# A change to a kernel

A Trainium2 kernel in raw Bass. Each change is traced through the code before it is run; then its result is given, and at the end why.

## The inputs

From the reference program:

~~~python
D_MODEL = 1024
BATCH = 1
SEQ = 1024
DEPTH = 1
N_META = 16
GRID_W = 64
BRANCH_W = D_MODEL // 2
D_MIX = 3 * BRANCH_W
NORM_EPS = 1e-6
NA_HD = 64
NA_HEADS = BRANCH_W // NA_HD
WIN_R = 8
WIN_C = 16
GLA_HEADS = 4
GLA_DV = BRANCH_W // GLA_HEADS
GLA_DK = GLA_DV // 2
GLA_KW = GLA_HEADS * GLA_DK
GLA_LR = 16
GLA_NORMALIZER = 16.0
GLA_CHUNK = 64
GLA_NORM_EPS = 1e-5
RW_N = 64
RW_HEADS = BRANCH_W // RW_N
RW_W_LORA = 64
RW_A_LORA = 64
RW_V_LORA = 32
RW_GN_EPS = 64e-5
CONV_W = 3
NA_COLS = 4 * BRANCH_W
GLA_COLS = 2 * GLA_KW + 2 * BRANCH_W + 2 * GLA_LR
RW_SHIFT_COLS = 3 * BRANCH_W + 2 * RW_W_LORA + 2 * RW_A_LORA
RW_COLS = RW_SHIFT_COLS + BRANCH_W
P_IN = NA_COLS + GLA_COLS + RW_COLS
_first_inputs = first_inputs
_narrow_inputs = first_inputs
DEPTH_2 = 2
N_MIXERS = 2
HEAD_DIM = 64
N_Q_HEADS = D_MODEL // HEAD_DIM
N_KV_HEADS = N_Q_HEADS // 4
GQA_GROUP = N_Q_HEADS // N_KV_HEADS
WINDOW = 128
BLOCK = 128
ROT_DIM = HEAD_DIM // 4
ROPE_THETA = 500000.0
def setup_inputs(seed=0):
    out = dict(first_inputs(seed))
    for name, value in second_inputs(seed + 1).items():
        if name != "x":
            out[name + "_2"] = value
    return out
def setup_inputs(seed=0):
    import zlib
    import numpy as np
    out = dict(_drawn_inputs(seed))
    spreads = {}
    factors = {'attn_sink_2': 64.0, 'lru_b_rgate_2': 55.421, 'lru_b_igate_2': 33.595}
    for name, (base, spread) in spreads.items():
        noise = np.random.default_rng([zlib.crc32(name.encode()), seed]).standard_normal(out[name].shape)
        drawn = base * np.exp(spread * noise) if base else spread * noise
        out[name] = __import__('jax').numpy.asarray(drawn.astype(out[name].dtype))
    for name, factor in factors.items():
        out[name] = (out[name] * factor).astype(out[name].dtype)
    return out
~~~

## The kernel

This version passes the check below. Parts that the changes do not touch are left out, as marked.

~~~python
from contextlib import ExitStack, contextmanager
import numpy as np
import concourse.bass as bass
from concourse import mybir
F32 = mybir.dt.float32
I32 = mybir.dt.int32
U32 = mybir.dt.uint32
ALU = mybir.AluOpType
ACT = mybir.ActivationFunctionType
AX = mybir.AxisListType
P = 128
D = 1024
KD = D // P
SEQ = 1024
META = 16
CH = 64
X0 = CH
M0 = X0 - META
COLS = X0 + SEQ
NT = SEQ // P
NC = SEQ // CH
SPANS = [(M0, 5 * CH + META), (6 * CH, 6 * CH), (12 * CH, 5 * CH)]
SEQ_SPANS = [(X0, 512), (X0 + 512, 512)]
HALVES = [(0, 512), (512, 512)]
BW = 512
NA_COLS, GLA_COLS = 4 * BW, 3 * BW + 32
RW0 = NA_COLS + GLA_COLS
HALF = (slice(0, 64), slice(64, 128))
WIN_R, WIN_C = 8, 16
RPB_R, RPB_C = 2 * WIN_R - 1, 2 * WIN_C - 1
RPB_PAD = CH
NEG = -1e30
RB = 4
DECAY = float(np.exp(-0.5))
ALPHA = 4 ** 0.25
LN_EPS = 1e-5
NE, FF, CAP = 16, 1024, 128
# ... lines 38 to 42 left out
        self.sem, self.n = sem, 0
    def up(self, by=1):
        self.n += by
        return self.sem, by
    def now(self):
        return self.sem, self.n
# ... lines 49 to 59 left out
    def sb(self, name, shape, dt=F32):
        return self.own(name, shape, dt)
    def sem(self, name):
        t = Tally(self.ctx.enter_context(self.nc.semaphore(f"{name}_{self.number}")))
        self.tallies.append(t)
        return t
# ... lines 66 to 68 left out
        for first in [n for n in numbers if n - 1 not in numbers]:
# ... lines 70 to 79 left out
        st = Stage(k, sb, ctx)
# ... lines 81 to 83 left out
    gp, done = k.nc.gpsimd, k.constants_done
# ... lines 85 to 92 left out
        gp.affine_select(out=ap, in_=ap, compare_op=ALU.is_ge, fill=0.0, base=base, pattern=[[col, cols]],
                         channel_multiplier=part).then_inc(*done.up())
# ... lines 95 to 116 left out
        g_in, zeroed = st.sem("norm_g_in"), st.sem("hnT_zeroed")
        squared, meaned, rooted, inverted = st.sem("squared"), st.sem("meaned"), st.sem("rooted"), st.sem("inverted")
        scaled, turned, stored = st.sem("scaled"), st.sem("turned"), st.sem("hnT_stored")
        n = NT + 1
        rows = [P] * NT + [META]
        col = [slice(X0 + t * P, X0 + (t + 1) * P) for t in range(NT)] + [slice(M0, X0)]
        src = [io["x"][0, t * P:(t + 1) * P, :] for t in range(NT)] + [io["meta"]]
        def sync(sp):
            sp.dma_start(gcol[:, :], io["norm_g_cols"]).then_inc(*g_in.up(16))
            for i in range(n):
                if i >= 4:
                    sp.wait_ge(turned.sem, i - 3)
                sp.dma_start(xt[i % 4][0:rows[i], :], src[i]).then_inc(*x_in[i % 4].up(16))
        def gpsimd(gp):
            gp.memset(hnT[:, :, 0:M0], 0.0).then_inc(*zeroed.up())
# ... lines 132 to 181 left out
def project(pe, ps, w, src, spans, banks, out_rows=P):
    for j, (col, n) in enumerate(spans):
        for d in range(KD):
            m = pe.matmul(ps[banks + j][0:out_rows, 0:n], w[:, d, 0:out_rows], src[:, d, col:col + n], start=d == 0,
                          stop=d == KD - 1)
        yield m
# ... lines 188 to 190 left out
def loop(st, n):
    st.restart()
    with st.nc.Fori(0, n) as i:
        yield i
        st.restart()
def attention_branch(k, c, ps, io, hnT, mix, sb):
    nc = k.nc
    with stage(k, sb) as st:
        NP, NR = BW // P, SEQ // CH
        wb = [st.sb(f"w_block{i}", [P, KD, P]) for i in range(4)]
        qT, kT, vT = st.sb("na_q", [P, COLS]), st.sb("na_k", [P, COLS]), st.sb("na_v", [P, COLS])
        gate = st.sb("na_gate", [P, SEQ])
        vt, vm = st.sb("na_v_tiles", [P, NC, P]), st.sb("na_v_meta", [META, P])
        bias = st.sb("na_bias", [P, NP * RPB_R, CH])
# ... lines 205 to 208 left out
        w3 = w_blocks(io["w_in"][0])
        g = st.sem("na_setup")
        bias_in = st.sem("na_bias_in")
        w_in = [st.sem(f"na_w_in{i}") for i in range(4)]
        projected, copied, sig, gated = st.sem("projected"), st.sem("qkv_copied"), st.sem("gate_sigmoid"), st.sem("gated")
# ... lines 214 to 216 left out
        pv, oscaled, oturned, outed = st.sem("pv"), st.sem("o_scaled"), st.sem("o_turned"), st.sem("outed")
        mix_out = st.sem("mix_out")
# ... lines 219 to 253 left out
        def sync(sp, p):
            for j in range(4):
                sp.dma_start(wb[j][:, :, :], w3[:, :, bass.ds(p * P + j * BW, P)]).then_inc(*w_in[j].up(16))
            sp.wait_ge(outed.sem, 2 * NR)
            sp.dma_start(mix[p], oT[:, :]).then_inc(*mix_out.up(16))
            sp.wait_ge(mix_out.sem, 16)
# ... lines 260 to 391 left out
    for d, at in ((0, 0), (1, CH - 1)):
# ... lines 393 to 397 left out
    back = slice(COLS - 1, X0 - 1, -1)
# ... lines 399 to 410 left out
        wb = [st.sb(f"w_block{i}", [P, KD, P]) for i in range(4)]
# ... lines 412 to 414 left out
        up, upb, upp = st.sb("gla_up", [16, 2, 2 * P]), st.sb("gla_up_bias", [P, 2, 2]), st.sb("gla_up_pair", [16, 2, P])
        ng = st.sb("gla_norm", [P, 1])
        gate, o = st.sb("gla_gate", [P, 2, SEQ]), st.sb("gla_out", [P, 2, SEQ])
        lw, cum, tmp, qe, ke = ([st.sb(f"gla_{n}{d}", [P, COLS]) for d in range(2)]
                                for n in ("log_decay", "sums", "tmp", "qe", "ke"))
        dec = [st.sb(f"gla_dec{d}", [P, NC + 1]) for d in range(2)]
        q2, k2, vc, kt, vt, at, ds = ([st.sb(f"gla_{n}{d}", [P, RB, P]) for d in range(2)]
                                      for n in ("q2", "k2", "vc", "kt", "vt", "at", "ds"))
        S = [st.sb(f"gla_state{d}", [P, RB + 1, P]) for d in range(2)]
        w3, base = w_blocks(io["w_in"][0]), NA_COLS
        both = lambda name: [st.sem(f"{name}{d}") for d in range(2)]
        g, small_in = st.sem("gla_setup"), st.sem("gla_small_in")
        w_in = [st.sem(f"gla_w_in{i}") for i in range(4)]
        projected, copied = st.sem("projected"), st.sem("copied")
        paired, ranked, biased = st.sem("up_paired"), both("low_rank"), both("biased")
        lowered, logged, zeroed, logsig, summed = both("lowered"), both("logged"), both("zeroed"), both("log_sigmoid"), both("summed")
        grown, ended, state0, scaled = both("grown"), both("ended"), both("state_zeroed"), st.sem("scaled")
# ... lines 432 to 434 left out
        squared, totalled, meaned, rooted, chain, normed = (both(n) for n in (
            "squared", "totalled", "meaned", "rooted", "norm_chain", "normed"))
        mix_out = st.sem("mix_out")
# ... lines 438 to 463 left out
        def sync(sp, p):
            for j, cols in enumerate((bass.ds(p * P + base, P), bass.ds(p * P + base + 256, P),
                                      bass.ds(p * 256 + base + BW, P), bass.ds(p * 256 + base + BW + P, P))):
                sp.dma_start(wb[j][:, :, :], w3[:, :, cols]).then_inc(*w_in[j].up(16))
            for j, cols in enumerate((bass.ds(p * 256 + base + 2 * BW, P), bass.ds(p * 256 + base + 2 * BW + P, P))):
                sp.wait_ge(projected.sem, 3 * (j + 1))
                sp.dma_start(wb[j][:, :, :], w3[:, :, cols]).then_inc(*w_in[j].up(16))
# ... lines 471 to 551 left out
        def gpsimd(gp, p):
            for d in range(2):
                gp.wait_ge(logged[d].sem, 2)
                gp.memset(lw[d][:, 0:M0], 0.0).then_inc(*zeroed[d].up())
                gp.memset(S[d][:, 0, :], 0.0).then_inc(*state0[d].up())
            gp.memset(o[:, :, :], 0.0).then_inc(*ozero.up())
# ... lines 558 to 683 left out
def rwkv_branch(k, c, ps, io, hnT, mix, sb):
    nc = k.nc
    with stage(k, sb) as st:
        wb = [st.sb(f"w_block{i}", [P, KD, P]) for i in range(3)]
# ... lines 688 to 691 left out
        kt, bt, at, rt = ([full(f"{n}{d}") for d in range(2)] for n in ("kt", "bt", "at", "rt"))
        gate, bonus, y = full("gate", SEQ), full("bonus", SEQ), kx
# ... lines 694 to 706 left out
        S = [st.sb(f"rw_state{d}", [P, P]) for d in range(2)]
        w3 = w_blocks(io["w_in"][0])
        both = lambda name: [st.sem(f"{name}{d}") for d in range(2)]
        g, small_in, small_done = st.sem("rw_setup"), st.sem("rw_small_in"), st.sem("rw_small_done")
        w_in = [st.sem(f"rw_w_in{i}") for i in range(3)]
        projected, copied, mixed_in = st.sem("projected"), st.sem("raw_copied"), st.sem("convolved")
        paired, ranked, lora = st.sem("up_paired"), st.sem("low_rank"), st.sem("lora")
        zeroed, state0, yzero = both("zeroed"), both("state_zeroed"), st.sem("y_zeroed")
        summed, before, grown, ended, alpha_k = (both(n) for n in ("summed", "before", "grown", "ended", "alpha_k"))
        squared, totalled, rooted, vv = st.sem("squared"), st.sem("totalled"), st.sem("rooted"), st.sem("prepared")
# ... lines 717 to 719 left out
        turned, turn_copied, sq, sq_copied, sqt, sqt_copied = (both(n) for n in (
            "turned", "turn_copied", "power", "power_copied", "power_T", "power_T_copied"))
# ... lines 722 to 726 left out
        mix_out = st.sem("mix_out")
# ... lines 728 to 756 left out
        def copy_raw(ac, raw, banks, first):
            for j, (col, n) in enumerate(SPANS):
                ac.wait_ge(projected.sem, 3 * first + j + 1)
                ac.activation(raw[:, 1 + col:1 + col + n], ps[banks + j][:, 0:n], ACT.Copy).then_inc(*copied.up())
# ... lines 761 to 778 left out
        def sync(sp, p):
            for i, j in enumerate((1, 0, 2)):
                sp.dma_start(wb[i][:, :, :], w3[:, :, bass.ds(p * P + RW0 + j * BW, P)]).then_inc(*w_in[i].up(16))
            sp.wait_ge(projected.sem, 3)
            sp.dma_start(wb[0][:, :, :], w3[:, :, bass.ds(p * P + RW0 + 3 * BW + 2 * P, P)]).then_inc(*w_in[0].up(16))
        def gpsimd(gp, p):
            for d in range(2):
                gp.memset(S[d][:, :], 0.0).then_inc(*state0[d].up())
                gp.memset(temps[d][2][:, 0:M0], 0.0).then_inc(*zeroed[d].up())
            gp.wait_ge(vv.sem, 16)
            gp.memset(y[:, 0:SEQ], 0.0).then_inc(*yzero.up())
# ... lines 790 to 1099 left out
        def norm_vector(ve, p):
# ... lines 1101 to 1108 left out
            for i in range(2):
                s, tmp = slice(512 * i, 512 * i + 512), temps[i][0][:, 0:512]
# ... lines 1111 to 1113 left out
                ve.scalar_tensor_tensor(y[:, s], y[:, s], col("ln_g"), tmp, ALU.mult, ALU.mult).then_inc(*n_chain[i].up())
                ve.wait_ge(*n_chain[i].now())
                ve.scalar_tensor_tensor(y[:, s], y[:, s], col("ln_b"), bonus[:, s], ALU.add, ALU.add).then_inc(*n_chain[i].up())
# ... lines 1117 to 1143 left out
def load_out_project(sp, src, blocks, w, wt, xt, src_in, w_in, taken, beside=lambda t: None):
# ... lines 1145 to 1170 left out
def block_one_out(k, ps, io, mix, X, sb):
    nc = k.nc
    with stage(k, sb) as st:
        blocks = 12
# ... lines 1175 to 1179 left out
        src_in, w_in = [st.sem(f"mix_in{i}") for i in range(4)], [st.sem(f"out_w_in{i}") for i in range(6)]
        g_in, h_in, used, taken = st.sem("final_g_in"), [st.sem(f"h_in{i}") for i in range(4)], st.sem("multiplied"), st.sem("added")
        squared, meaned, rooted, inverted, scaled = (st.sem(n) for n in (
            "squared", "meaned", "rooted", "inverted", "scaled"))
        def sync(sp):
            def x_tile(t):
                sp.dma_start(xin[t % 4][:, :], io["x"][0, t * P:(t + 1) * P, :]).then_inc(*h_in[t % 4].up(16))
            sp.dma_start(g[:, :], io["final_norm_g"].partition_broadcast(P)).then_inc(*g_in.up(16))
            load_out_project(sp, mix, blocks, io["w_out"][0], wt, xt, src_in, w_in, taken, x_tile)
        def tensor(pe):
            out_products(pe, ps, blocks, wt, xt, src_in, w_in, used, taken)
        def vector(ve):
            ve.wait_ge(g_in.sem, 16)
            for t in range(NT):
                ve.wait_ge(used.sem, t + 1)
                ve.wait_ge(h_in[t % 4].sem, 16 * (t // 4 + 1))
                if t:
                    ve.wait_ge(squared.sem, t)
                    ve.wait_ge(scaled.sem, t)
                for h in range(2):
                    s = slice(512 * h, 512 * h + 512)
                    ve.tensor_tensor(y[:, s], ps[2 * (t % 4) + h][:, :], xin[t % 4][:, s], ALU.add).then_inc(*taken.up())
                ve.wait_ge(squared.sem, t + 1)
                ve.tensor_scalar(stat[:, 0:1], stat[:, 0:1], 1.0 / D, 1e-6, ALU.mult, ALU.add).then_inc(*meaned.up())
                ve.wait_ge(rooted.sem, t + 1)
                ve.reciprocal(stat[:, 1:2], stat[:, 0:1]).then_inc(*inverted.up())
                ve.wait_ge(inverted.sem, t + 1)
                ve.scalar_tensor_tensor(X[:, t, :], y[:, :], stat[:, 1:2], g[:, :], ALU.mult, ALU.mult).then_inc(*scaled.up())
        def scalar(ac):
            for t in range(NT):
                ac.wait_ge(taken.sem, 2 * (t + 1))
                if t:
                    ac.wait_ge(inverted.sem, t)
                ac.activation(dump[:, :], y[:, :], ACT.Square, accum_out=stat[:, 0:1]).then_inc(*squared.up())
                ac.wait_ge(meaned.sem, t + 1)
                ac.activation(stat[:, 0:1], stat[:, 0:1], ACT.Sqrt).then_inc(*rooted.up())
        sync(nc.sync)
        tensor(nc.tensor)
        vector(nc.vector)
# ... lines 1219 to 1224 stand in the diff
        y, dump, g, b = st.sb("y_tile", [P, D]), st.sb("squares", [P, D]), st.sb("ln_g", [P, D]), st.sb("ln_b", [P, D])
        stat = st.sb("ln_stats", [P, 6])
        src_in, w_in = [st.sem(f"mix_in{i}") for i in range(4)], [st.sem(f"out_w_in{i}") for i in range(4)]
        ln_in, used, taken, totalled, meaned = (st.sem(n) for n in ("ln_in", "multiplied", "added", "totalled", "meaned"))
        squared, varied, rooted, inverted, shifted, normed, scaled, stored = (st.sem(n) for n in (
            "squared", "varied", "rooted", "inverted", "shifted", "normed", "scaled", "stored"))
        def sync(sp):
            sp.dma_start(g[:, :], io["ln_mix_g_2"][layer].partition_broadcast(P)).then_inc(*ln_in.up(16))
            sp.dma_start(b[:, :], io["ln_mix_b_2"][layer].partition_broadcast(P)).then_inc(*ln_in.up(16))
            load_out_project(sp, mix, blocks, w, wt, xt, src_in, w_in, taken)
        def gpsimd(gp):
            gp.wait_ge(ln_in.sem, 32)
            for t in range(NT):
                gp.wait_ge(scaled.sem, t + 1)
                gp.tensor_tensor(X[:, t, :], y[:, :], b[:, :], ALU.add).then_inc(*stored.up())
        def tensor(pe):
            out_products(pe, ps, blocks, wt, xt, src_in, w_in, used, taken)
        def vector(ve):
            ve.wait_ge(ln_in.sem, 32)
            for t in range(NT):
# ... lines 1245 to 1247 left out
                for h in range(2):
                    s = slice(512 * h, 512 * h + 512)
                    ve.scalar_tensor_tensor(y[:, s], X[:, t, s], ALPHA, ps[2 * (t % 4) + h][:, :], ALU.mult, ALU.add,
                                            accum_out=stat[:, 3 + h:4 + h]).then_inc(*taken.up())
# ... lines 1252 to 1263 left out
        def scalar(ac):
            for t in range(NT):
                ac.wait_ge(meaned.sem, t + 1)
                ac.activation(dump[:, :], y[:, :], ACT.Square, bias=stat[:, 0:1],
                              accum_out=stat[:, 1:2]).then_inc(*squared.up())
# ... lines 1269 to 1293 left out
    def scalar(ac):
        for i in range(0, 2 * NT, 2):
            ac.wait_ge(turned.sem, i + 1)
            ac.activation(*part(i), ACT.Copy).then_inc(*even.up())
    def vector(ve):
        for i in range(1, 2 * NT, 2):
            ve.wait_ge(turned.sem, i + 1)
            ve.tensor_copy(*part(i)).then_inc(*odd.up())
# ... lines 1302 to 1304 left out
def windowed_attention(k, c, ps, io, X, mix, sb):
    nc = k.nc
    with stage(k, sb) as st:
        HQ, HK, HD = 16, 4, 64
        BAND = 3 * P
        xT = st.sb("xT", [P, KD, SEQ])
        wb = [st.sb(f"w_block{i}", [P, KD, P]) for i in range(3)]
# ... lines 1312 to 1315 left out
        raw, tmp, oT = st.sb("a_raw", [P, SEQ]), st.sb("a_tmp", [P, SEQ]), st.sb("ao", [P, 2, SEQ])
# ... lines 1317 to 1319 left out
        w3 = w_blocks(io["attn_w_qkv_2"][0])
        g, small_in, wv_in = st.sem("a_setup"), st.sem("a_small_in"), st.sem("a_wv_in")
        w_in = [st.sem(f"a_w_in{i}") for i in range(3)]
        vmade, vtaken, projected, raw_copied, turned, sined, cosined, rotated = (st.sem(n) for n in (
            "v_made", "v_taken", "projected", "raw_copied", "rot_turned", "sined", "cosined", "rotated"))
        v_grouped, scored, chain, maxed, exped, normed, p_turned, p_copied, pv, o_taken = (st.sem(n) for n in (
            "v_grouped", "scored", "chain", "maxed", "exped", "normed", "p_turned", "p_copied", "pv", "o_taken"))
        mix_out = st.sem("mix_out")
# ... lines 1328 to 1365 left out
        def sync(sp, i):
            for half in HALF:
                sp.dma_start(wb[0][:, :, half], w3[:, :, bass.ds(i * HD + HQ * HD, HD)]).then_inc(*w_in[0].up(16))
            for x in range(2):
                sp.dma_start(wb[1 + x][:, :, :], w3[:, :, bass.ds(i * 2 * P + x * P, P)]).then_inc(*w_in[1 + x].up(16))
            sp.wait_ge(o_taken.sem, n)
            sp.dma_start(mix[bass.ds(2 * i, 2), :, :].rearrange("x p t -> p x t"), oT[:, :, :]).then_inc(*mix_out.up(16))
            sp.wait_ge(mix_out.sem, 16)
        def gpsimd(gp, i):
            for b in range(3):
                for j, (col, m) in enumerate(HALVES):
                    s = slice(col, col + m)
                    gp.wait_ge(raw_copied.sem, 2 * b + j + 1)
                    gp.tensor_tensor(outs(b, s), raw[:, s], cos[:, s], ALU.mult).then_inc(*cosined.up())
            gp.tensor_copy(vg[:, :, :], vt[:, :, bass.ds(i * HD, HD)]).then_inc(*v_grouped.up())
# ... lines 1381 to 1419 left out
        def scalar(ac, i):
# ... lines 1421 to 1428 left out
            for k in range(n + 2):
                if k < n:
                    u = items[k][0]
                    ac.wait_ge(maxed.sem, k + 1)
                    for h in range(2):
                        ac.activation(s_sb[u][:, h, :], s_sb[u][:, h, :], ACT.Exp, bias=stat[u][:, 1, h:h + 1],
                                      accum_out=stat[u][:, 3, h:h + 1]).then_inc(*exped.up())
# ... lines 1436 to 1445 left out
        def vector(ve, i):
# ... lines 1447 to 1454 left out
            for k in range(n + 1):
# ... lines 1456 to 1471 left out
                if k >= 1:
# ... lines 1473 to 1478 left out
                    for h in range(2):
                        ve.tensor_scalar(s_sb[u][:, h, :], s_sb[u][:, h, :], stat[u][:, 4, h:h + 1], None,
                                         ALU.mult).then_inc(*normed.up())
        setup_gpsimd(nc.gpsimd)
        setup_sync(nc.sync)
        transpose_x(nc, c, ps, X, xT, st)
        setup_tensor(nc.tensor)
        setup_scalar(nc.scalar)
        with loop(st, HK) as i:
            sync(nc.sync, i)
            gpsimd(nc.gpsimd, i)
            tensor(nc.tensor, i)
            scalar(nc.scalar, i)
            vector(nc.vector, i)
# ... lines 1493 to 1515 stand in the diff
                         (bg[:, 0].rearrange("p a b -> p (a b)"), "lru_b_rgate_2"),
                         (bg[:, 1].rearrange("p a b -> p (a b)"), "lru_b_igate_2"),
# ... lines 1518 to 1527 stand in the diff
            ve.wait_ge(small_in.sem, 80)
            ve.scalar_tensor_tensor(e, L, -1.0, L, ALU.mult, ALU.min).then_inc(*series.up())
            ve.wait_ge(grown.sem, 1)
            ve.tensor_scalar(s, e, 2.0, None, ALU.add).then_inc(*series.up())
            ve.wait_ge(*series.now())
            ve.reciprocal(s, s).then_inc(*series.up())
            ve.wait_ge(*series.now())
            ve.tensor_tensor(s, s, e, ALU.mult).then_inc(*series.up())
            ve.wait_ge(*series.now())
# ... lines 1537 to 1545 stand in the diff
            ve.wait_ge(*series.now())
# ... lines 1547 to 1676 stand in the diff
        x_rows, y_rows = rows
        ring = st.sb("ring", [P, SLABS, 2, HALF_FF])
        spare = [st.sb(f"m_spare{i}", [P, KD, P]) for i in range(4)]
        xg, xs, hs = st.sb("m_picked", [P, D]), st.sb("m_picked_T", [P, D]), st.sb("m_hidden_T", [P, FF])
        hid, ys, wr = st.sb("m_hidden", [P, FF]), st.sb("m_ys", [P, D]), st.sb("m_router", [P, KD, NE])
        affT, top = st.sb("m_aff", [NE, SEQ]), st.sb("m_top", [NE, CAP])
        at, atf = st.sb("m_top_at", [NE, CAP], U32), st.sb("m_top_at_float", [NE, CAP])
        gates, tokens = st.sb("m_gates", [P, NE]), st.sb("m_tokens", [P, NE], I32)
        stat, aff = [st.sb(f"m_st{i}", [P, 6]) for i in range(NT)], [st.sb(f"m_aff_tile{i}", [P, NE]) for i in range(4)]
        landed = [st.sem(f"slab_landed{i}") for i in range(SLABS)]
# ... lines 1687 to 1690 left out
        gathered, scattered = k.swaps[layer]
# ... lines 1692 to 1694 left out
        ln_in, y_in = st.sem("ln_in"), [st.sem(f"y_in{t}") for t in range(NT)]
        total, mean, squared, varied, rooted, flipped, shifted, normed, scaled, stored, out_done = (st.sem(n) for n in (
            "total", "mean", "squared", "varied", "rooted", "flipped", "shifted", "normed", "scaled", "stored", "out_done"))
# ... lines 1698 to 1704 left out
        def sync(sp):
            sp.dma_start(wr[:, :, :], io["moe_w_router_2"][layer].rearrange("(k p) e -> p k e",
                                                                           p=P)).then_inc(*router_in.up(16))
            for e in range(NE):
                for i in range(SLABS):
                    if e:
                        sp.wait_ge(used.sem, SLABS * (e - 1) + i + 1)
                    sp.dma_start(ring[:, i, :, :], slab(e, i)).then_inc(*landed[i].up(16))
# ... lines 1713 to 1783 left out
        def scalar(ac):
            for dst in rows:
                ac.dma_start(dst.rearrange("(t p) d -> p t d", p=P), X[:, :, :]).then_inc(*rows_out.up(16))
            for k in range(NT + 1):
# ... lines 1788 to 1792 left out
                if k >= 1:
                    u = (k - 1) % 4
                    ac.wait_ge(maxed.sem, 2 * k)
                    ac.activation(aff[u][:, :], ps[2 * u][:, 0:NE], ACT.Exp, bias=stat[u][:, 1:2],
                                  accum_out=stat[u][:, 2:3]).then_inc(*exped.up())
# ... lines 1798 to 1973 left out
        ps = [ctx.enter_context(nc.psum_tensor(f"bank{i}", [P, 512], F32)) for i in range(8)]
# ... lines 1975 to 2019 left out
def kernel(**inputs):
# ... lines 2021 to 2024 left out
    io = {name: nc.dram_tensor(f"in_{name}", a.shape, mybir.dt.from_np(a.dtype), kind="ExternalInput").ap()
          for name, a in arrays.items()}
    out = nc.dram_tensor("out", (1, SEQ, D), F32, kind="ExternalOutput").ap()
    mix = nc.dram_tensor("mix", (12, P, SEQ), F32, kind="Internal").ap()
# ... lines 2029 to 2031 left out
~~~

## The check

Each version is built for the chip and then run in the instruction-level simulator with its race detector on. The run must end, and the outputs must be finite and agree with the reference within bounds. A version can fail by a data race, a semaphore race, a deadlock, NaN or inf, wrong values, a read of memory that it has not written, or a refusal by the build. The simulator fills memory that was never written with NaN and refuses most reads of bytes that still belong to an earlier tile. The race detector takes semaphore waits and drains, with what follows from them, as order. Queue order serves between TensorE's matmuls and transposes, except in the row-tile case below; on another engine it does not order a compute instruction's write after an earlier compute instruction's read, whatever the distance. It also counts as data races, when nothing orders them, two engines on one PSUM bank and 32-partition quadrant, reads included; two matmuls from different row tiles of one tiling mode into one bank and quadrant; and two Pool instructions in which different Q7 cores both read or both write the same 16 partitions, the cores being counted from each operand's start partition. A wait on an engine's compute instruction covers its earlier compute instructions. Most reads of SBUF or PSUM bytes last written under another tensor's name are refused, padding included.

## Change 1, to the kernel above

~~~diff
--- before.py
+++ after.py
@@ -1219,6 +1219,8 @@
         scalar(nc.scalar)
 def mixer_out(k, ps, io, mix, blocks, w, layer, X, sb):
     nc = k.nc
+    if layer == 1:
+        return
     with stage(k, sb) as st:
         wt = st.sb("out_w", [P, blocks, D])
         xt = [st.sb(f"out_in{i}", [P, blocks, P]) for i in range(4)]
@@ -1493,23 +1495,32 @@
 def lru(k, c, ps, io, X, mix, sb):
     nc = k.nc
     with stage(k, sb) as st:
-        BLK = 256
-        xT = st.sb("xT", [P, KD, SEQ])
-        wb = [st.sb(f"w_block{i}", [P, KD, P]) for i in range(4)]
-        gate, raw, xc = st.sb("l_gate", [P, 2, SEQ]), st.sb("l_raw", [P, SEQ + 3]), st.sb("l_xc", [P, 2, SEQ])
-        rr, ii, aa, uu, hh = ([st.sb(f"l_{n}{u}", [P, SEQ]) for u in range(4)] for n in ("r", "i", "a", "u", "h"))
+        BLK, N = 256, 4
+        xT, gT = st.sb("xT", [P, KD, SEQ]), st.sb("l_gT", [P, KD, SEQ])
+        wb = [st.sb(f"w_block{i}", [P, KD, P]) for i in range(3)]
         wg = st.sb("l_wg", [P, 2, 2, 2, BLK])
+        raw, xc = st.sb("l_raw", [P, 2, SEQ + 3]), st.sb("l_xc", [P, 2, SEQ])
+        rr, ii, aa = ([st.sb(f"l_{n}{u}", [P, SEQ]) for u in range(4)] for n in "ria")
+        sq = st.sb("l_sq", [P, SEQ])
         cw, cb, bg, lam = st.sb("l_cw", [P, 4, 8]), st.sb("l_cb", [P, 8]), st.sb("l_bg", [P, 2, 2, 8]), st.sb("l_lam", [P, 2, 8])
         sm = [st.sb(f"l_sm{i}", [P, 2, 8]) for i in range(4)]
+        lst, eps = [st.sb(f"ln_stats{i}", [P, 7]) for i in range(2)], st.sb("ln_eps", [P, 1])
+        wide = lambda t: t.rearrange("p k c -> p (k c)")
+        y, ln_g = [wide(wb[0][:, :, :]), wide(wb[1][:, :, :])], wide(wb[2][:, :, :])
+        ln_b = wg[:, :, :, :, :].rearrange("p a b c f -> p (a b c f)")[:, 0:D]
+        wo = xT
         w3 = w_blocks(io["lru_w_in_2"][0])
         small_in, zeroed, series, grown = st.sem("l_small_in"), st.sem("l_zeroed"), st.sem("l_series"), st.sem("l_series_exp")
-        w_in, wg_in = [st.sem(f"l_w_in{i}") for i in range(4)], st.sem("l_wg_in")
+        w_in, wg_in, wo_in, ln_in = [st.sem(f"l_w_in{i}") for i in range(3)], st.sem("l_wg_in"), st.sem("l_wo_in"), st.sem("ln_in")
         projected, raw_copied, convolved, gated_in, gates = (st.sem(n) for n in (
             "projected", "raw_copied", "convolved", "gates_in", "gates"))
-        logged, decayed, moved, tanhed, united, rooted, first, scaled, scanned = (st.sem(n) for n in (
-            "logged", "decayed", "moved", "tanhed", "united", "rooted", "first", "scaled", "scanned"))
-        gsq, gpoly, gsig, gelu, merged, outed, mix_out = (st.sem(n) for n in (
-            "gelu_squared", "gelu_poly", "gelu_sigmoid", "gelu", "merged", "outed", "mix_out"))
+        logged, scaled_in, decayed, tanhed, moved, united, rooted, first, scanned = (st.sem(n) for n in (
+            "logged", "scaled_in", "decayed", "tanhed", "moved", "united", "rooted", "first", "scanned"))
+        gsq, gpoly, gsig, gelu, merged, outed = (st.sem(n) for n in (
+            "gelu_squared", "gelu_poly", "gelu_sigmoid", "gelu", "merged", "outed"))
+        out_made, out_taken, totalled, meaned, squared, l_chain, rstd, shifted, normed, scaled, stored = (st.sem(n) for n in (
+            "out_made", "out_taken", "totalled", "meaned", "squared", "ln_chain", "rstd", "shifted", "normed", "scaled",
+            "stored"))
         lanes = [(x, z) for x in range(2) for z in range(2)]
         def setup_sync(sp):
             for t, n in ((cw[:, :, :].rearrange("p a b -> p (a b)"), "lru_conv_w_2"), (cb[:, :], "lru_conv_b_2"),
@@ -1518,10 +1529,13 @@
                          (lam[:, :, :].rearrange("p a b -> p (a b)"), "lru_lambda_2")):
                 sp.dma_start(t, io[n + "_cols"]).then_inc(*small_in.up(16))
         def setup_gpsimd(gp):
-            gp.memset(raw[:, :], 0.0).then_inc(*zeroed.up())
+            gp.memset(raw[:, :, :], 0.0).then_inc(*zeroed.up())
+            gp.wait_ge(*zeroed.now())
+            gp.memset(eps[:, :], LN_EPS).then_inc(*zeroed.up())
         def setup_scalar(ac):
             ac.wait_ge(series.sem, 1)
             ac.activation(sm[0][:, :, :], sm[0][:, :, :], ACT.Exp).then_inc(*grown.up())
+            ac.wait_ge(zeroed.sem, 2)
         def setup_vector(ve):
             e, s, s2, acc = (x[:, :, :] for x in sm)
             L = lam[:, :, :]
@@ -1537,9 +1551,9 @@
             ve.tensor_tensor(s2, s, s, ALU.mult).then_inc(*series.up())
             ve.wait_ge(*series.now())
             ve.tensor_scalar(acc, s2, 1.0 / 19, None, ALU.mult).then_inc(*series.up())
-            for k in (17, 15, 13, 11, 9, 7, 5, 3):
+            for j in (17, 15, 13, 11, 9, 7, 5, 3):
                 ve.wait_ge(*series.now())
-                ve.scalar_tensor_tensor(acc, acc, 1.0 / k, s2, ALU.add, ALU.mult).then_inc(*series.up())
+                ve.scalar_tensor_tensor(acc, acc, 1.0 / j, s2, ALU.add, ALU.mult).then_inc(*series.up())
             ve.wait_ge(*series.now())
             ve.scalar_tensor_tensor(acc, acc, 1.0, s, ALU.add, ALU.mult).then_inc(*series.up())
             ve.tensor_scalar(L, L, -1.0, 0.0, ALU.mult, ALU.max).then_inc(*series.up())
@@ -1547,130 +1561,263 @@
             ve.scalar_tensor_tensor(L, acc, 2.0, L, ALU.mult, ALU.add).then_inc(*series.up())
             ve.wait_ge(*series.now())
             ve.tensor_scalar(L, L, -8.0, None, ALU.mult).then_inc(*series.up())
-        def sync(sp, n):
-            for x in range(4):
-                col = n * BLK + (x % 2) * P + (D if x < 2 else 0)
-                sp.dma_start(wb[x][:, :, :], w3[:, :, bass.ds(col, P)]).then_inc(*w_in[x].up(16))
-            for q, name in enumerate(("lru_w_rgate_2", "lru_w_igate_2")):
-                for z in range(2):
-                    sp.dma_start(wg[:, q, z], io[name][0, z][n].rearrange("(c p) f -> p c f", p=P)).then_inc(*wg_in.up(16))
-            sp.wait_ge(outed.sem, 2)
-            sp.dma_start(mix[bass.ds(2 * n, 2), :, :].rearrange("x p t -> p x t"), gate[:, :, :]).then_inc(*mix_out.up(16))
-            sp.wait_ge(mix_out.sem, 16)
-        def gpsimd(gp, n):
-            for x in range(2):
-                gp.wait_ge(scanned.sem, 2 * x + 2)
-                gp.tensor_tensor(hh[2 * x][:, :], hh[2 * x][:, :], hh[2 * x + 1][:, :], ALU.add).then_inc(*merged.up())
-        def tensor(pe, n):
-            for x in range(2):
-                pe.wait_ge(w_in[x].sem, 16)
-                for m in project(pe, ps, wb[x], xT, HALVES, 3 * x):
-                    m.then_inc(*projected.up())
-            pe.wait_ge(wg_in.sem, 64)
-            pe.wait_ge(convolved.sem, 8)
-            for q in range(2):
+            ve.wait_ge(*series.now())
+        def sync(sp):
+            def block(m):
+                n, kind, x = m // 4, m // 2 % 2, m % 2
+                col = n * BLK + x * P + (0 if kind else D)
+                if m >= 3:
+                    sp.wait_ge(projected.sem, 2 * (m - 2))
+                sp.dma_start(wb[m % 3][:, :, :], w3[:, :, col:col + P]).then_inc(*w_in[m % 3].up(16))
+            def gate_weights(n):
+                if n:
+                    sp.wait_ge(gated_in.sem, 16 * n)
+                for q, name in enumerate(("lru_w_rgate_2", "lru_w_igate_2")):
+                    for z in range(2):
+                        sp.dma_start(wg[:, q, z], io[name][0, z][n].rearrange("(c p) f -> p c f", p=P)).then_inc(*wg_in.up(16))
+            for m in range(3):
+                block(m)
+            gate_weights(0)
+            for m in range(3, 6):
+                block(m)
+            for n in range(1, N):
+                for m in range(4 * n + 2, min(4 * n + 6, 4 * N)):
+                    block(m)
+                gate_weights(n)
+            sp.wait_ge(projected.sem, 32)
+            out = io["lru_w_out_2"][0].rearrange("(b p) n -> p b n", p=P)
+            for b in range(0, KD, 2):
+                sp.dma_start(wo[:, b:b + 2, :], out[:, b:b + 2, :]).then_inc(*wo_in.up(16))
+            sp.dma_start(ln_g, io["ln_mix_g_2"][1].partition_broadcast(P)).then_inc(*ln_in.up(16))
+            sp.wait_ge(gated_in.sem, 64)
+            sp.dma_start(ln_b, io["ln_mix_b_2"][1].partition_broadcast(P)).then_inc(*ln_in.up(16))
+        def tensor(pe):
+            def blocks(n, kind):
+                for x in range(2):
+                    m = 4 * n + 2 * kind + x
+                    pe.wait_ge(w_in[m % 3].sem, 16 * (m // 3 + 1))
+                    if kind == 0 and n >= 2 and x == 0:
+                        pe.wait_ge(gates.sem, 16 * (n - 1))
+                    if kind == 1 and n:
+                        pe.wait_ge(gelu.sem, 4 * (n - 1) + 2 * x + 2)
+                    for out in project(pe, ps, wb[m % 3], xT, HALVES, 4 * kind + 2 * x):
+                        out.then_inc(*projected.up())
+            def gate_products(n):
+                pe.wait_ge(wg_in.sem, 64 * (n + 1))
+                pe.wait_ge(convolved.sem, 8 * (n + 1))
+                pe.wait_ge(raw_copied.sem, 4 * min(n + 2, N))
                 for u, (x, z) in enumerate(lanes):
-                    for j, (col, m_) in enumerate(HALVES):
-                        if q:
-                            pe.wait_ge(gates.sem, 2 * u + j + 1)
-                        for h in range(2):
-                            m = pe.matmul(ps[2 * u + j][:, :], wg[:, q, z, h, x * P:(x + 1) * P], xc[:, h, col:col + m_],
-                                          start=h == 0, stop=h == 1)
-                        m.then_inc(*gated_in.up())
-            pe.wait_ge(gates.sem, 16)
-            for x in range(2):
-                pe.wait_ge(w_in[2 + x].sem, 16)
-                for m in project(pe, ps, wb[2 + x], xT, HALVES, 3 * x):
-                    m.then_inc(*projected.up())
-        def scalar(ac, n):
-            for x in range(2):
-                for j, (col, m_) in enumerate(HALVES):
-                    ac.wait_ge(projected.sem, 2 * x + j + 1)
-                    if x:
-                        ac.wait_ge(convolved.sem, 4)
-                    ac.activation(raw[:, 2 + col:2 + col + m_], ps[3 * x + j][:, :], ACT.Copy).then_inc(*raw_copied.up())
-            for q, dst in enumerate((rr, ii)):
+                    for q in range(2):
+                        for j, (col, w) in enumerate(HALVES):
+                            s = 2 * (2 * u + q) + j
+                            if s >= 4:
+                                pe.wait_ge(gates.sem, 16 * n + s - 3)
+                            for h in range(2):
+                                out = pe.matmul(ps[s % 4][:, :], wg[:, q, z, h, x * P:(x + 1) * P], xc[:, h, col:col + w],
+                                                start=h == 0, stop=h == 1)
+                            out.then_inc(*gated_in.up())
+            blocks(0, 0)
+            blocks(0, 1)
+            for n in range(N):
+                if n < N - 1:
+                    blocks(n + 1, 0)
+                gate_products(n)
+                if n < N - 1:
+                    blocks(n + 1, 1)
+            pe.wait_ge(gates.sem, 64)
+            pe.wait_ge(wo_in.sem, 64)
+            def out_blocks(t, bs):
+                for h in range(2):
+                    for b in bs:
+                        out = pe.matmul(ps[2 * (t % 4) + h][:, :], gT[:, b, t * P:(t + 1) * P],
+                                        wo[:, b, 512 * h:512 * h + 512], start=b == 0, stop=b == KD - 1)
+                return out
+            pe.wait_ge(outed.sem, 6)
+            for t in range(4):
+                if t == 2:
+                    pe.wait_ge(gelu.sem, 4 * N)
+                out_blocks(t, range(6))
+            pe.wait_ge(outed.sem, 8)
+            for t in range(4):
+                out_blocks(t, range(6, 8)).then_inc(*out_made.up())
+            for t in range(4, NT):
+                pe.wait_ge(out_taken.sem, 2 * (t - 3))
+                out_blocks(t, range(KD)).then_inc(*out_made.up())
+        def scalar(ac):
+            def copy_raw(n):
+                for x in range(2):
+                    if n:
+                        ac.wait_ge(convolved.sem, 8 * (n - 1) + 4 * (x + 1))
+                    for j, (col, w) in enumerate(HALVES):
+                        ac.wait_ge(projected.sem, 8 * n + 2 * x + j + 1)
+                        ac.activation(raw[:, x, 2 + col:2 + col + w], ps[2 * x + j][:, :], ACT.Copy).then_inc(*raw_copied.up())
+            def gelu_square(n):
+                for x in range(2):
+                    for j, (col, w) in enumerate(HALVES):
+                        ac.wait_ge(projected.sem, 8 * n + 4 + 2 * x + j + 1)
+                        ac.activation(gT[:, 2 * n + x, col:col + w], ps[4 + 2 * x + j][:, :], ACT.Square).then_inc(*gsq.up())
+            def gelu_sigmoid(n):
+                for x in range(2):
+                    for j, (col, w) in enumerate(HALVES):
+                        s = slice(col, col + w)
+                        ac.wait_ge(gpoly.sem, 2 * (4 * n + 2 * x + j + 1))
+                        ac.activation(gT[:, 2 * n + x, s], gT[:, 2 * n + x, s], ACT.Sigmoid,
+                                      scale=2 * (2 / np.pi) ** 0.5).then_inc(*gsig.up())
+            def gate_sigmoids(n):
                 for u, (x, z) in enumerate(lanes):
-                    for j, (col, m_) in enumerate(HALVES):
-                        ac.wait_ge(gated_in.sem, 8 * q + 2 * u + j + 1)
-                        ac.activation(dst[u][:, col:col + m_], ps[2 * u + j][:, :], ACT.Sigmoid,
-                                      bias=bg[:, q, z, bass.ds(2 * n + x, 1)]).then_inc(*gates.up())
-            for u in range(4):
-                ac.wait_ge(logged.sem, u + 1)
-                ac.activation(aa[u][:, :], rr[u][:, :], ACT.Exp).then_inc(*decayed.up())
-            for u in range(4):
-                ac.wait_ge(decayed.sem, u + 1)
-                ac.activation(uu[u][:, :], aa[u][:, :], ACT.Square).then_inc(*moved.up())
-                ac.activation(rr[u][:, :], rr[u][:, :], ACT.Tanh).then_inc(*tanhed.up())
-            for u in range(4):
-                ac.wait_ge(united.sem, u + 1)
-                ac.activation(uu[u][:, :], uu[u][:, :], ACT.Sqrt, scale=-1.0).then_inc(*rooted.up())
-            for x in range(2):
-                for j, (col, m_) in enumerate(HALVES):
-                    s, tmp = slice(col, col + m_), uu[2 * x]
-                    ac.wait_ge(projected.sem, 4 + 2 * x + j + 1)
-                    ac.wait_ge(scanned.sem, 4)
-                    ac.activation(tmp[:, s], ps[3 * x + j][:, :], ACT.Square).then_inc(*gsq.up())
-                for j, (col, m_) in enumerate(HALVES):
-                    s, tmp = slice(col, col + m_), uu[2 * x]
-                    ac.wait_ge(gpoly.sem, 2 * (2 * x + j + 1))
-                    ac.activation(tmp[:, s], tmp[:, s], ACT.Sigmoid, scale=2 * (2 / np.pi) ** 0.5).then_inc(*gsig.up())
-        def vector(ve, n):
-            for x in range(2):
-                ve.wait_ge(raw_copied.sem, 2 * x + 2)
-                ve.tensor_scalar(xc[:, x, :], raw[:, 0:SEQ], cw[:, 0, bass.ds(2 * n + x, 1)], cb[:, bass.ds(2 * n + x, 1)],
-                                 ALU.mult, ALU.add).then_inc(*convolved.up())
-                for j in range(1, 4):
-                    ve.wait_ge(*convolved.now())
-                    ve.scalar_tensor_tensor(xc[:, x, :], raw[:, j:j + SEQ], cw[:, j, bass.ds(2 * n + x, 1)], xc[:, x, :],
-                                            ALU.mult, ALU.add).then_inc(*convolved.up())
-            ve.wait_ge(*convolved.now())
-            for u, (x, z) in enumerate(lanes):
-                ve.wait_ge(gates.sem, 8 + 2 * u + 2)
-                ve.tensor_scalar(rr[u][:, :], rr[u][:, :], lam[:, z, bass.ds(2 * n + x, 1)], None,
-                                 ALU.mult).then_inc(*logged.up())
-                ve.tensor_tensor(ii[u][:, :], ii[u][:, :], xc[:, x, :], ALU.mult).then_inc(*scaled.up())
-            for u in range(4):
-                ve.wait_ge(moved.sem, u + 1)
-                ve.wait_ge(tanhed.sem, u + 1)
-                ve.scalar_tensor_tensor(uu[u][:, :], uu[u][:, :], 1.0, rr[u][:, :], ALU.add, ALU.mult).then_inc(*united.up())
-            for u, (x, z) in enumerate(lanes):
-                at = 0 if z == 0 else SEQ - 1
-                back = slice(0, SEQ) if z == 0 else slice(SEQ - 1, None, -1)
-                ve.wait_ge(rooted.sem, u + 1)
-                ve.memset(uu[u][:, at:at + 1], 1.0).then_inc(*first.up())
-                ve.wait_ge(*first.now())
-                ve.wait_ge(scaled.sem, u + 1)
-                ve.tensor_tensor(uu[u][:, :], uu[u][:, :], ii[u][:, :], ALU.mult).then_inc(*first.up())
-                ve.wait_ge(*first.now())
-                ve.tensor_tensor_scan(hh[u][:, back], aa[u][:, back], uu[u][:, back], 0.0, ALU.mult,
-                                      ALU.add).then_inc(*scanned.up())
-            for x in range(2):
-                tmp = uu[2 * x]
-                for j, (col, m_) in enumerate(HALVES):
-                    s, z = slice(col, col + m_), ps[3 * x + j][:, :]
-                    ve.wait_ge(gsq.sem, 2 * x + j + 1)
-                    ve.tensor_scalar(tmp[:, s], tmp[:, s], 0.044715, 1.0, ALU.mult, ALU.add).then_inc(*gpoly.up())
-                    ve.wait_ge(*gpoly.now())
-                    ve.tensor_tensor(tmp[:, s], tmp[:, s], z, ALU.mult).then_inc(*gpoly.up())
-                for j, (col, m_) in enumerate(HALVES):
-                    s, z = slice(col, col + m_), ps[3 * x + j][:, :]
-                    ve.wait_ge(gsig.sem, 2 * x + j + 1)
-                    ve.tensor_tensor(gate[:, x, s], z, tmp[:, s], ALU.mult).then_inc(*gelu.up())
-                ve.wait_ge(*gelu.now())
-                ve.wait_ge(merged.sem, x + 1)
-                ve.tensor_tensor(gate[:, x, :], gate[:, x, :], hh[2 * x][:, :], ALU.mult).then_inc(*outed.up())
+                    if n:
+                        ac.wait_ge(scanned.sem, 4 * (n - 1) + u + 1)
+                        ac.wait_ge(outed.sem, 2 * (n - 1) + x + 1)
+                    for q, dst in enumerate((rr, ii)):
+                        for j, (col, w) in enumerate(HALVES):
+                            s = 2 * (2 * u + q) + j
+                            ac.wait_ge(gated_in.sem, 16 * n + s + 1)
+                            ac.activation(dst[u][:, col:col + w], ps[s % 4][:, :], ACT.Sigmoid,
+                                          bias=bg[:, q, z, 2 * n + x:2 * n + x + 1]).then_inc(*gates.up())
+            def decays(n):
+                for u in range(4):
+                    ac.wait_ge(logged.sem, 4 * n + u + 1)
+                    ac.activation(aa[u][:, :], rr[u][:, :], ACT.Exp).then_inc(*decayed.up())
+                    ac.activation(rr[u][:, :], rr[u][:, :], ACT.Tanh).then_inc(*tanhed.up())
+                    ac.wait_ge(*decayed.now())
+                    if n or u:
+                        ac.wait_ge(united.sem, 4 * n + u)
+                    ac.activation(sq[:, :], aa[u][:, :], ACT.Square).then_inc(*moved.up())
+            def roots(n):
+                for u in range(4):
+                    ac.wait_ge(united.sem, 4 * n + u + 1)
+                    ac.activation(rr[u][:, :], rr[u][:, :], ACT.Sqrt, scale=-1.0).then_inc(*rooted.up())
+            copy_raw(0)
+            gelu_square(0)
+            gelu_sigmoid(0)
+            copy_raw(1)
+            for n in range(N):
+                gate_sigmoids(n)
+                decays(n)
+                if n < N - 1:
+                    gelu_square(n + 1)
+                roots(n)
+                if n < N - 1:
+                    gelu_sigmoid(n + 1)
+                if n < N - 2:
+                    copy_raw(n + 2)
+            ac.preload_act_table_set("natural_log_exp_and_others")
+            for i in range(NT + 1):
+                if i < NT:
+                    s = lst[i % 2]
+                    ac.wait_ge(meaned.sem, i + 1)
+                    ac.activation(sq[:, :], y[i % 2], ACT.Square, bias=s[:, 3:4], accum_out=s[:, 4:5]).then_inc(*squared.up())
+                    ac.wait_ge(*squared.now())
+                    ac.activation(s[:, 4:5], s[:, 4:5], ACT.Ln, bias=eps[:, :], scale=1.0 / D).then_inc(*l_chain.up())
+                    ac.wait_ge(*l_chain.now())
+                    ac.activation(s[:, 5:6], s[:, 4:5], ACT.Exp, scale=-0.5).then_inc(*rstd.up())
+                if i >= 1:
+                    s = lst[(i - 1) % 2]
+                    ac.wait_ge(shifted.sem, i)
+                    ac.activation(y[(i - 1) % 2], y[(i - 1) % 2], ACT.Identity, bias=s[:, 6:7],
+                                  scale=s[:, 5:6]).then_inc(*normed.up())
+        def vector(ve):
+            def convolve(n):
+                for x in range(2):
+                    ve.wait_ge(raw_copied.sem, 4 * n + 2 * x + 2)
+                    if n:
+                        ve.wait_ge(gated_in.sem, 16 * n)
+                    col = 2 * n + x
+                    ve.tensor_scalar(xc[:, x, :], raw[:, x, 0:SEQ], cw[:, 0, col:col + 1], cb[:, col:col + 1], ALU.mult,
+                                     ALU.add).then_inc(*convolved.up())
+                    for j in range(1, 4):
+                        ve.wait_ge(*convolved.now())
+                        ve.scalar_tensor_tensor(xc[:, x, :], raw[:, x, j:j + SEQ], cw[:, j, col:col + 1], xc[:, x, :],
+                                                ALU.mult, ALU.add).then_inc(*convolved.up())
+            def gelu_poly(n):
+                for x in range(2):
+                    for j, (col, w) in enumerate(HALVES):
+                        t = gT[:, 2 * n + x, col:col + w]
+                        ve.wait_ge(gsq.sem, 4 * n + 2 * x + j + 1)
+                        ve.tensor_scalar(t, t, 0.044715, 1.0, ALU.mult, ALU.add).then_inc(*gpoly.up())
+                        ve.wait_ge(*gpoly.now())
+                        ve.tensor_tensor(t, t, ps[4 + 2 * x + j][:, :], ALU.mult).then_inc(*gpoly.up())
+            def gelu_end(n):
+                for x in range(2):
+                    for j, (col, w) in enumerate(HALVES):
+                        t = gT[:, 2 * n + x, col:col + w]
+                        ve.wait_ge(gsig.sem, 4 * n + 2 * x + j + 1)
+                        ve.tensor_tensor(t, ps[4 + 2 * x + j][:, :], t, ALU.mult).then_inc(*gelu.up())
+            convolve(0)
+            gelu_poly(0)
+            gelu_end(0)
+            for n in range(N):
+                for u, (x, z) in enumerate(lanes):
+                    ve.wait_ge(gates.sem, 16 * n + 4 * (u + 1))
+                    ve.tensor_scalar(rr[u][:, :], rr[u][:, :], lam[:, z, 2 * n + x:2 * n + x + 1], None,
+                                     ALU.mult).then_inc(*logged.up())
+                    ve.wait_ge(convolved.sem, 8 * (n + 1))
+                    ve.tensor_tensor(ii[u][:, :], ii[u][:, :], xc[:, x, :], ALU.mult).then_inc(*scaled_in.up())
+                for u in range(4):
+                    ve.wait_ge(moved.sem, 4 * n + u + 1)
+                    ve.wait_ge(tanhed.sem, 4 * n + u + 1)
+                    ve.scalar_tensor_tensor(rr[u][:, :], sq[:, :], 1.0, rr[u][:, :], ALU.add, ALU.mult).then_inc(*united.up())
+                if n < N - 1:
+                    ve.wait_ge(*scaled_in.now())
+                    convolve(n + 1)
+                    gelu_poly(n + 1)
+                for u, (x, z) in enumerate(lanes):
+                    at = 0 if z == 0 else SEQ - 1
+                    back = slice(0, SEQ) if z == 0 else slice(SEQ - 1, None, -1)
+                    ve.wait_ge(rooted.sem, 4 * n + u + 1)
+                    ve.memset(rr[u][:, at:at + 1], 1.0).then_inc(*first.up())
+                    ve.wait_ge(*first.now())
+                    ve.wait_ge(scaled_in.sem, 4 * n + u + 1)
+                    ve.tensor_tensor(ii[u][:, :], rr[u][:, :], ii[u][:, :], ALU.mult).then_inc(*first.up())
+                    ve.wait_ge(*first.now())
+                    ve.tensor_tensor_scan(rr[u][:, back], aa[u][:, back], ii[u][:, back], 0.0, ALU.mult,
+                                          ALU.add).then_inc(*scanned.up())
+                if n < N - 1:
+                    gelu_end(n + 1)
+                for x in range(2):
+                    ve.wait_ge(merged.sem, 2 * n + x + 1)
+                    ve.tensor_tensor(gT[:, 2 * n + x, :], gT[:, 2 * n + x, :], rr[2 * x][:, :], ALU.mult).then_inc(*outed.up())
+            for i in range(NT + 2):
+                if i < NT:
+                    s = lst[i % 2]
+                    ve.wait_ge(out_made.sem, i + 1)
+                    if i >= 2:
+                        ve.wait_ge(stored.sem, i - 1)
+                    for h in range(2):
+                        cols = slice(512 * h, 512 * h + 512)
+                        ve.scalar_tensor_tensor(y[i % 2][:, cols], X[:, i, cols], ALPHA, ps[2 * (i % 4) + h][:, :], ALU.mult,
+                                                ALU.add, accum_out=s[:, h:h + 1]).then_inc(*out_taken.up())
+                    ve.wait_ge(*out_taken.now())
+                    ve.tensor_tensor(s[:, 2:3], s[:, 0:1], s[:, 1:2], ALU.add).then_inc(*totalled.up())
+                    ve.wait_ge(*totalled.now())
+                    ve.tensor_scalar(s[:, 3:4], s[:, 2:3], -1.0 / D, None, ALU.mult).then_inc(*meaned.up())
+                if 1 <= i <= NT:
+                    s = lst[(i - 1) % 2]
+                    if i == 1:
+                        ve.wait_ge(ln_in.sem, 32)
+                    ve.wait_ge(rstd.sem, i)
+                    ve.tensor_tensor(s[:, 6:7], s[:, 3:4], s[:, 5:6], ALU.mult).then_inc(*shifted.up())
+                    ve.wait_ge(normed.sem, i)
+                    ve.tensor_tensor(y[(i - 1) % 2], y[(i - 1) % 2], ln_g, ALU.mult).then_inc(*scaled.up())
+        def gpsimd(gp):
+            for n in range(N):
+                for x in range(2):
+                    gp.wait_ge(scanned.sem, 4 * n + 2 * x + 2)
+                    gp.tensor_tensor(rr[2 * x][:, :], rr[2 * x][:, :], rr[2 * x + 1][:, :], ALU.add).then_inc(*merged.up())
+            gp.wait_ge(ln_in.sem, 32)
+            for t in range(NT):
+                gp.wait_ge(scaled.sem, t + 1)
+                gp.tensor_tensor(X[:, t, :], y[t % 2], ln_b, ALU.add).then_inc(*stored.up())
         setup_sync(nc.sync)
         setup_gpsimd(nc.gpsimd)
         transpose_x(nc, c, ps, X, xT, st)
         setup_scalar(nc.scalar)
         setup_vector(nc.vector)
-        with loop(st, 4) as n:
-            sync(nc.sync, n)
-            gpsimd(nc.gpsimd, n)
-            tensor(nc.tensor, n)
-            scalar(nc.scalar, n)
-            vector(nc.vector, n)
+        sync(nc.sync)
+        gpsimd(nc.gpsimd)
+        tensor(nc.tensor)
+        scalar(nc.scalar)
+        vector(nc.vector)
 def moe(k, c, ps, io, layer, X, rows, out, sb):
     nc = k.nc
     with stage(k, sb) as st:
~~~

### Trace

1. Hunks in order.
 - `mixer_out`: returns at once when `layer == 1`, so that stage is skipped.
 - `lru` buffers: adds `gT`, `sq`, `lst`, `eps`, and a two-half `raw`. Drops `gate`, `uu`, `hh` and `wb[3]`. `y`, `ln_g`, `ln_b` and `wo` become views of `wb`, `wg` and `xT`.
 - Semaphores: `wo_in`, `ln_in`, `scaled_in`, `out_made`, `rstd` and others; `mix_out` goes.
 - Setup: `memset` of `raw` in three dims, a second memset of `eps`, scalar waits `zeroed` 2; the series variable is renamed; one final `series` wait.
 - Body: the `loop(st, 4)` becomes straight code with N = 4. Raw projections use banks 0-3, gate projections banks 4-7, gate products banks `s % 4`, and the output product banks `2 * (t % 4) + h`. LayerNorm is fused in.

2. Space. Old: xT 32 KiB, wb 16, gate 8, raw 4, xc 8, twenty rows 80, wg 8, about 156 KiB. New: xT 32, gT 32, wb 12, wg 8, raw 8, xc 8, twelve rows 48, sq 4, about 152 KiB. It does not grow.

3. Weight slots. `block(m)` writes `wb[m % 3]` after `projected` reaches `2 * (m - 2)`. For m = 3 that is 2, the end of block 0's two groups; for m = 9 it is 14, the end of block 6; for m = 15 it is 26, the end of block 12. The tensor order is (0,0), (0,1), (1,0), (1,1), ..., so m ascends. `w_in[m % 3]` is waited at `16 * (m // 3 + 1)`, and each increment follows the matmuls that waited for the previous one. No semaphore race arises there. `wg_in` steps by 64, and the next four DMAs follow `gated_in` 16n. That closes.

4. Does the sync queue deadlock? For n = 1 it issues m = 6 to 9, then `gate_weights(1)`. Block 9 needs `projected` 14, which needs `blocks(1, 1)`, which follows `gate_products(0)`. That one needs `wg_in` 64, `convolved` 8 and `raw_copied` 8. Scalar runs `copy_raw(1)` before its loop, after `projected` 9 to 12, and those come from `blocks(1, 0)`, issued ahead of `gate_products(0)`. Everything is reachable. For n = 3, `raw_copied` 4 * min(5, 4) = 16 comes from `copy_raw(3)` at the end of trip 1. No cycle appears.

5. Banks 0-3 under raw projections. `blocks(n, 0)` waits `pe.wait_ge(gates.sem, 16 * (n - 1))` only if `n >= 2`. For n = 2 this is 16: all of `gate_products(0)` has been read. Raw 1 was read before that, since `gate_products(0)` waited `raw_copied` 8. For n = 3 the value is 32 and the same holds.

6. What protects the banks at n = 1? Tensor issues `blocks(0, 0)` into banks 0-3, `blocks(0, 1)` into banks 4-7, then `blocks(1, 0)` into banks 0-3 again. Waits met on the way: `w_in[m % 3]` for m = 0 to 5 and nothing else. `kind == 0 and n >= 2` is false at n = 1, and `kind == 1 and n` is false at n = 0.
 The readers of raw 0 are `ac.activation(raw[:, x, 2 + col:...], ps[2 * x + j][:, :], ACT.Copy).then_inc(*raw_copied.up())`, increments 1 to 4. The first tensor wait on `raw_copied` is in `gate_products(0)`, after `blocks(1, 0)`.

7. Could the order come through the DMA instead? Block 4, the first with n = 1, waits `projected` 4, and block 5 waits `projected` 6. Both are tensor counts. Gate weights for n = 0 have no wait. So the path into the matmul of m = 4 contains only tensor and sync events. The scalar read of `ps[0]` waits `projected` 1 and may still be pending. The write to bank 0 by m = 4 is unordered with that read. In practice a DMA of some microseconds lies between, but that is not order. The Trainium skill's PSUM page says that TensorE writing while ScalarE reads the same bank and quadrant is a collision. This is a data race.

8. Scalar neighbours in `decays(n)`: `ac.activation(aa[u], rr[u], ACT.Exp)` is followed directly by `ac.activation(rr[u], rr[u], ACT.Tanh)`. The first reads `rr[u]`, the second overwrites the same 4 KiB. The removed code had `ac.wait_ge(decayed.sem, u + 1)` ahead of the Tanh. The new `ac.wait_ge(*decayed.now())` stands after the Tanh. At n = 0, u = 0 the only wait ahead of both is `logged` 1, which precedes the read. The check does not let queue order on ScalarE order a write after an earlier read. This is a second unordered pair, met on all sixteen passes.

9. `sq` is shared by the four lanes: Square waits `united` 4n + u, so the last reader is done. At n = 1, u = 0 that is 4. That closes. For `rr`, the next `gate_sigmoids` waits `scanned` and `outed`, and lane u = 1 at n = 1 waits `outed` 1, which follows `merged` 1, Pool's read of `rr[1]`. That closes too.

10. Banks 4-7: `blocks(n, 1)` waits `gelu` `4 * (n - 1) + 2 * x + 2`; for n = 1, x = 0 that is 2, the last reads of banks 4 and 5. Scalar's Square of each bank precedes vector's read by `gsq`. In the tail, `gates` 64 frees banks 0-3 and `gelu` 16 at t = 2 frees 4-7. For t = 4, `out_taken` 2 frees banks 0 and 1.

11. Tail aliases. `wo` overwrites `xT` after `projected` 32, the last projection. `ln_g` in `wb[2]` follows the same wait; `ln_b` in `wg` follows `gated_in` 64. `y` in `wb[0]` and `wb[1]` is written by vector after `out_made` 1, later than all projections. All are views of the same tensors, so names match. `y[i % 2]` is rewritten after `stored` i - 1, Pool's read. LayerNorm statistics `s[:, 4:5]` are separated by `squared` and `l_chain` waits.

12. Setup: `raw` pads and `eps` are memset, and scalar waits `zeroed` 2 before the first copy; vector reads `raw` after `raw_copied`. No unwritten read is seen. The final `series` wait covers `lam`.

13. Weighing. Two orderings are missing on every schedule: the reuse of banks 0-3 by the n = 1 raw projection, and the Tanh over the Exp's input. The bank pair comes earlier in the program, and both are of the same kind. Values would probably be right by timing, so no other failure is expected ahead of them. The callers of `mixer_out` and `preload_act_table_set` are not printed or described, which leaves a small doubt. The forecast is a report of a data race.

Verdict before the run: it fails with a data race (chance of passing: 4 in 100).

### Result

The version failed with a data race.

~~~text
PsumBankConflict: PSUM bank conflict (core 0): PE WRITE(bank0) and the earlier Activation READ(bank0) both use PSUM bank 0, partitions 0-31, and nothing orders them: the earlier instruction is Activation instruction #1777 and engine PE is only synchronized with Activation instructions through #1775.
Prior Instruction I-10484 : ACT Activation wait:S[projected_11]>=1 out=[dt.float32@l_raw_11_set+2:[[2054, 128], [1, 512]]] in=[dt.float32@bank0_set:[[512, 128], [1, 512]], 0, 1, 0] func=ActivationFunctionType.Copy  update:S[raw_copied_11]++1
Current Instruction I-9947 :  PE Matmult wait:S[l_w_in1_11]>=32 out=[dt.float32@bank0_set:[[512, 128], [1, 512]]] in=[dt.float32@xT_11_set:[[8192, 128], [1, 512]], dt.float32@w_block1_11_set:[[1024, 128], [1, 128]]] start_tensor_calc=True stop_tensor_calc=False tile_size=(128, 128) tile_position=(0, 0) 
~~~

## Trying a fix

Steps 6 and 7 found it: PE's `w_in1` wait for 32 marks block 4, whose write to bank0 may overtake Activation #1777, the Copy after `projected` 1; PE knows only #1775. A `raw_copied` wait for 4 is needed. Step 8's Exp/Tanh pair needs the `decayed` wait between them.

~~~diff
--- before.py
+++ after.py
@@ -1597,4 +1597,6 @@
                     m = 4 * n + 2 * kind + x
                     pe.wait_ge(w_in[m % 3].sem, 16 * (m // 3 + 1))
+                    if kind == 0 and n == 1 and x == 0:
+                        pe.wait_ge(raw_copied.sem, 4)
                     if kind == 0 and n >= 2 and x == 0:
                         pe.wait_ge(gates.sem, 16 * (n - 1))
@@ -1679,6 +1681,6 @@
                     ac.wait_ge(logged.sem, 4 * n + u + 1)
                     ac.activation(aa[u][:, :], rr[u][:, :], ACT.Exp).then_inc(*decayed.up())
+                    ac.wait_ge(*decayed.now())
                     ac.activation(rr[u][:, :], rr[u][:, :], ACT.Tanh).then_inc(*tanhed.up())
-                    ac.wait_ge(*decayed.now())
                     if n or u:
                         ac.wait_ge(united.sem, 4 * n + u)
~~~

`raw_copied` 4 covers all four reads of banks 0-3 and needs only `projected` 1 to 4, already issued, so no cycle forms. The moved wait orders Tanh after Exp's read and still precedes Square's read of `aa[u]`. Later bank reuse, including `gate_products(3)` through `convolved` 32, and the tail close on a recount. No space or semaphore count changes; the left-out `transpose_x` lines are the chief remaining risk. Chance of passing: 87 in 100.

The patched version passed the check.

The run confirms that the reported race is gone; the patched version was not run on a chip. The `raw_copied` wait for 4 cures it, with slightly more order than needed: block 4 writes banks 0 and 1, yet also waits for the Copies of banks 2 and 3, which gives up that overlap. The Tanh hunk keeps Tanh behind a completed Exp. That step 8's pair "needs the `decayed` wait" is not proven.

## Why change 1 failed

The deciding rule is in the check: two engines on one PSUM bank and quadrant need order, reads included, and a count gives none against a ScalarE read unless something that raises it follows that read. Here neither the PE nor the DMA events did. Before the change, `pe.wait_ge(convolved.sem, 8)` and the `gates` waits stood between uses of the banks within a trip, and `loop` called `st.restart()` between trips. The body of `restart` is left out, so that it ordered one trip after another is inferred. The Trainium skill's PSUM page says that a TensorE write meeting a ScalarE read there raises an error and can corrupt the read.

On a chip the results can be wrong and the run can end with that error if the two overlap; DMA time may usually hide it (not run).

The trace in hindsight. The forecast of a data race was right. Steps 6 and 7 decided it: no wait on the Copies of `copy_raw(0)` stood ahead of the n = 1 raw projection.

Step 8 called Exp then Tanh on `rr[u]` "a second unordered pair", and step 13 counted it among "Two orderings are missing on every schedule". The first run stopped at the bank pair, and the patched version carried both hunks when it passed. It stays a reading of the stated rule, not something the check reported.

The pass of the patched version leaves no checker fault in the rest, `preload_act_table_set` and the skipped `mixer_out` included; both had been left open.

To carry over. When a loop is unrolled and software-pipelined, check for each PSUM bank the first reuse separately: a guard such as `n >= 2` must leave the write of n = 1 ordered after the reads of what n = 0 wrote, by a direct wait or through a chain of waits.
